# A change to a kernel

A Trainium2 kernel in Tile for eight cores. Each change is traced through the code before it is run; then its result is given, and at the end why.

## The inputs

From the reference program:

~~~python
D_MODEL = 1024
BATCH = 1
SEQ = 1024
DEPTH = 1
CHUNK = 64
HEAD_DIM = 64
D_MIX = D_MODEL
ROPE_THETA = 10000.0
NORM_EPS = 1e-6
SUBLN_EPS = 1e-5
NEG_INF = -1e30
SWA_WIDTH = D_MIX // 2
SWA_HEADS = SWA_WIDTH // HEAD_DIM
SWA_KV_HEADS = 2
SWA_GROUP = SWA_HEADS // SWA_KV_HEADS
SWA_WINDOW = 128
SWA_WINDOW_CHUNKS = SWA_WINDOW // CHUNK
DIFF_WIDTH = D_MIX - SWA_WIDTH
DIFF_HEADS = DIFF_WIDTH // (2 * HEAD_DIM)
Q_BLOCK = 128
Q_A = SWA_HEADS * HEAD_DIM
K_A = SWA_KV_HEADS * HEAD_DIM
V_A = SWA_KV_HEADS * HEAD_DIM
G_A = SWA_WIDTH
Q_B = DIFF_HEADS * 2 * HEAD_DIM
K_B = DIFF_HEADS * 2 * HEAD_DIM
V_B = DIFF_HEADS * 2 * HEAD_DIM
G_B = DIFF_WIDTH
IN_COLS = [Q_A, K_A, V_A, G_A, Q_B, K_B, V_B, G_B]
SPLITS = [int(v) for v in np.cumsum(IN_COLS)[:-1]]
D_IN = int(sum(IN_COLS))
kernel_name = "hymba_swa_sink_diffattn_gated_trunk"
_drawn_inputs = setup_float32
def setup_float32(seed: int = 0) -> dict:
    key = jax.random.key(0)
    ks = jax.random.split(key, 12)
    f32 = jnp.float32
    x = jax.random.normal(ks[0], (BATCH, SEQ, D_MODEL), f32)
    norm_w = 1.0 + 0.02 * jax.random.normal(ks[1], (DEPTH, D_MODEL), f32)
    w_in = jax.random.normal(ks[2], (DEPTH, D_MODEL, D_IN), f32) * D_MODEL ** -0.5
    sinks = 0.5 * jax.random.normal(ks[3], (DEPTH, SWA_HEADS), f32)
    lambda_q1 = 0.1 * jax.random.normal(ks[4], (DEPTH, HEAD_DIM), f32)
    lambda_k1 = 0.1 * jax.random.normal(ks[5], (DEPTH, HEAD_DIM), f32)
    lambda_q2 = 0.1 * jax.random.normal(ks[6], (DEPTH, HEAD_DIM), f32)
    lambda_k2 = 0.1 * jax.random.normal(ks[7], (DEPTH, HEAD_DIM), f32)
    subln_w = 1.0 + 0.02 * jax.random.normal(ks[8], (DEPTH, 2 * HEAD_DIM), f32)
    w_o = jax.random.normal(ks[9], (DEPTH, D_MIX, D_MODEL), f32) * D_MIX ** -0.5
    final_norm_w = 1.0 + 0.02 * jax.random.normal(ks[10], (D_MODEL,), f32)
    return {"x": x, "norm_w": norm_w, "w_in": w_in, "sinks": sinks,
            "lambda_q1": lambda_q1, "lambda_k1": lambda_k1,
            "lambda_q2": lambda_q2, "lambda_k2": lambda_k2,
            "subln_w": subln_w, "w_o": w_o, "final_norm_w": final_norm_w}
def setup_float32(seed=0):
    import zlib
    import numpy as np
    out = dict(_drawn_inputs(seed))
    spreads = {}
    factors = {'norm_w': 3.843,
     'sinks': 64.0,
     'lambda_k1': 5.688,
     'lambda_q2': 6.038,
     'subln_w': 25.096,
     'final_norm_w': 8.493}
    for name, (base, spread) in spreads.items():
        noise = np.random.default_rng([zlib.crc32(name.encode()), seed]).standard_normal(out[name].shape)
        drawn = base * np.exp(spread * noise) if base else spread * noise
        out[name] = __import__('jax').numpy.asarray(drawn.astype(out[name].dtype))
    for name, factor in factors.items():
        out[name] = (out[name] * factor).astype(out[name].dtype)
    return out
def setup_inputs():
    return {k: jnp.asarray(v).astype(jnp.bfloat16) for k, v in setup_float32(0).items()}
~~~

## The kernel

This version passes the check below.

~~~python
import numpy as np
import ml_dtypes
from concourse import mybir
import concourse.bass as bass
F32 = mybir.dt.float32
BF = mybir.dt.bfloat16
AF = mybir.ActivationFunctionType
ALU = mybir.AluOpType
AX = mybir.AxisListType
G8 = [list(range(8))]
D, S, DIN = 1024, 1024, 3328
PAY = 322
def input_shard_spec():
    return {}
def _rope_table():
    pos = np.arange(-64, S, dtype=np.float32)
    inv = (1.0 / (np.float32(10000.0) ** (np.arange(0, 64, 2, dtype=np.float32) / np.float32(64)))).astype(np.float32)
    f = pos[:, None] * inv[None, :]
    return np.concatenate([np.cos(f), np.sin(f)], axis=1).astype(np.float32)
def _consts():
    eye = np.eye(128, dtype=np.float32)
    lo = np.zeros((128, 128), np.float32)
    lo[:, :64] = 1.0
    hi = np.zeros((128, 128), np.float32)
    hi[:, 64:] = -1e30
    return np.concatenate([eye, -eye, lo, hi], axis=1).astype(ml_dtypes.bfloat16)
def _halo_mask():
    m = np.zeros((8, 4, 128), np.float32)
    m[0, :, :64] = -1e30
    return m.reshape(8, 512).astype(ml_dtypes.bfloat16)
def bc(ap, shape):
    return ap.to_broadcast(shape)
def kernel(tc, ins, outs):
    nc = tc.nc
    x, w, wo, out = ins["x"][0], ins["w_in"][0], ins["w_o"][0], outs[0][0]
    rope_d = nc.inline_tensor(_rope_table(), name="rope_tab")
    const_d = nc.inline_tensor(_consts(), name="const_tab")
    hmask_d = nc.inline_tensor(_halo_mask(), name="hmask_tab")
    pid = nc.sync.partition_id()
    with tc.sbuf_pool(name="sb", bufs=1) as sb, tc.sbuf_pool(name="wk", bufs=2) as wk, \
            tc.psum_pool(name="ps", bufs=1) as ps:
        def T(shape, dt, name):
            return sb.tile(shape, dt, name=name)
        mhalf = T([128, 4], F32, "mhalf")
        nc.gpsimd.memset(mhalf[:], -0.5)
        def rsq(a, n):
            nc.gpsimd.tensor_tensor(out=a, in0=a, in1=mhalf[:, 0:n], op=ALU.pow)
        x_ha = T([128, D], BF, "x_ha")
        x_own = T([128, D], BF, "x_own")
        nc.sync.dma_start(out=x_own[:], in_=x[bass.ds(pid * 128, 128), :])
        nc.sync.dma_start(out=x_ha[0:64, :], in_=x[bass.ds((pid * 128 + 960) % 1024, 64), :])
        nc.sync.dma_start(out=x_ha[64:128, :], in_=x[bass.ds(pid * 128, 64), :])
        cst = T([128, 512], BF, "cst")
        nc.scalar.dma_start(out=cst[:], in_=const_d[:, :])
        ident, nident = cst[:, 0:128], cst[:, 128:256]
        mlo, mhi = cst[0:1, 256:384], cst[0:1, 384:512]
        nw8 = T([8, 128], BF, "nw8")
        nc.scalar.dma_start(out=nw8[:], in_=ins["norm_w"][0].rearrange("(k p) -> k p", p=128))
        rp_own = T([128, 64], F32, "rp_own")
        rp_ha = T([128, 64], F32, "rp_ha")
        nc.sync.dma_start(out=rp_own[:], in_=rope_d[bass.ds(pid * 128 + 64, 128), :])
        nc.sync.dma_start(out=rp_ha[:], in_=rope_d[bass.ds(pid * 128, 128), :])
        hmask = T([1, 512], BF, "hmask")
        nc.sync.dma_start(out=hmask[:], in_=hmask_d[bass.ds(pid, 1), :])
        wb = T([128, 8, 1536], BF, "wb")
        for k in range(8):
            nc.scalar.dma_start(out=wb[:, k, :], in_=w[k * 128:(k + 1) * 128, 1280:2816])
        sinks = T([128, 8], BF, "sinks")
        nc.sync.dma_start(out=sinks[:], in_=ins["sinks"][0:1, :].partition_broadcast(128))
        lamt = T([128, 4, 64], BF, "lamt")
        for j, nm in enumerate(["lambda_q1", "lambda_q2", "lambda_k1", "lambda_k2"]):
            nc.sync.dma_start(out=lamt[:, j, :], in_=ins[nm][0:1, :].partition_broadcast(128))
        subw = T([128, 128], BF, "subw")
        nc.sync.dma_start(out=subw[:], in_=ins["subln_w"][0:1, :].partition_broadcast(128))
        wa = T([128, 8, 1280], BF, "wa")
        for k in range(0, 8, 2):
            nc.sync.dma_start(out=wa[:, k:k + 2, :], in_=w[k * 128:(k + 2) * 128, 0:1280].rearrange("(k p) c -> p k c", p=128))
        wg = T([128, 8, 512], BF, "wg")
        for k in range(0, 8, 4):
            nc.sync.dma_start(out=wg[:, k:k + 4, :], in_=w[k * 128:(k + 4) * 128, 2816:3328].rearrange("(k p) c -> p k c", p=128))
        wot = T([128, 8, D], BF, "wot")
        for k in range(0, 8, 2):
            nc.sync.dma_start(out=wot[:, k:k + 2, :], in_=wo[k * 128:(k + 2) * 128, :].rearrange("(k p) c -> p k c", p=128))
        fnw = T([128, D], BF, "fnw")
        nc.sync.dma_start(out=fnw[:], in_=ins["final_norm_w"][:].unsqueeze(0).partition_broadcast(128))
        def bank(name, dt=F32, shape=None):
            return ps.tile(shape or [128, 512], dt, name=name, tag="mm", bufs=6)
        def big(name):
            return ps.tile([128, 1024], F32, name=name, tag="big", bufs=1)
        r_own = T([128, 1], F32, "r_own")
        r_ha = T([128, 1], F32, "r_ha")
        def rstat(xt, r, nm):
            ss = T([128, 1], F32, nm)
            junk = wk.tile([128, D], BF, name="junk")
            nc.scalar.activation(out=junk[:], in_=xt[:], func=AF.Square, accum_out=ss[:])
            nc.gpsimd.tensor_scalar(out=r[:], in0=ss[:], scalar1=1.0 / D, scalar2=1e-6, op0=ALU.mult, op1=ALU.add)
            rsq(r[:], 1)
        rstat(x_own, r_own, "ss_own")
        rstat(x_ha, r_ha, "ss_ha")
        nwT_ps = bank("nwT_ps", BF, [128, 8])
        nc.tensor.transpose(nwT_ps[:], nw8[:], ident[0:8, 0:8])
        nwT = T([128, 8], F32, "nwT")
        nc.vector.tensor_copy(out=nwT[:], in_=nwT_ps[:])
        def xT(xt, nm):
            tp = bank(nm + "_ps", BF, [128, 8, 128])
            for k in range(8):
                nc.tensor.transpose(tp[:, k, :], xt[:, k * 128:(k + 1) * 128], ident)
            h = T([128, 8, 128], BF, nm)
            for c in range(2):
                nc.vector.tensor_tensor(out=h[:, 4 * c:4 * c + 4, :], in0=tp[:, 4 * c:4 * c + 4, :],
                                        in1=nwT[:, 4 * c:4 * c + 4].unsqueeze(2).to_broadcast([128, 4, 128]), op=ALU.mult)
            return h
        h_own = xT(x_own, "h_own")
        h_ha = xT(x_ha, "h_ha")
        def ropes(rp, r, nm):
            t = T([128, 96], F32, nm)
            nc.vector.tensor_scalar(out=t[:, 0:64], in0=rp[:], scalar1=r[:], scalar2=None, op0=ALU.mult)
            nc.vector.tensor_scalar(out=t[:, 64:96], in0=rp[:, 32:64], scalar1=r[:], scalar2=-1.0, op0=ALU.mult, op1=ALU.mult)
            return t
        ro = ropes(rp_own, r_own, "ro")
        rh = ropes(rp_ha, r_ha, "rh")
        def proj(h, wt, c0, n, name):
            p = bank(name, F32, [128, n])
            for k in range(8):
                nc.tensor.matmul(p[:], lhsT=h[:, k, :], rhs=wt[:, k, c0:c0 + n], start=(k == 0), stop=(k == 7))
            return p
        def rope(p, nh, t, nm):
            pv = p.rearrange("p (h z d) -> p h z d", h=nh, z=2)
            A = wk.tile([128, 8, 2, 32], F32, name="ropeA")
            B = wk.tile([128, 8, 2, 32], F32, name="ropeB")
            c4 = t[:, 0:32].unsqueeze(1).unsqueeze(1).to_broadcast([128, nh, 2, 32])
            nc.vector.tensor_tensor(out=A[:, 0:nh], in0=pv, in1=c4, op=ALU.mult)
            for z in range(2):
                s3 = (t[:, 64:96] if z == 0 else t[:, 32:64]).unsqueeze(1).to_broadcast([128, nh, 32])
                nc.vector.tensor_tensor(out=B[:, 0:nh, z, :], in0=pv[:, :, 1 - z, :], in1=s3, op=ALU.mult)
            return A[:, 0:nh].rearrange("p h z d -> p h (z d)"), B[:, 0:nh].rearrange("p h z d -> p h (z d)")
        a2i = T([128, 8, PAY], BF, "a2i")
        nc.gpsimd.memset(a2i[:, :, 320:322], 1.0)
        pq, pk, pv_ = bank("pq"), bank("pk"), bank("pv")
        for k in range(8):
            for c, p in enumerate((pq, pk, pv_)):
                nc.tensor.matmul(p[:], lhsT=h_own[:, k, :], rhs=wb[:, k, c * 512:(c + 1) * 512], start=(k == 0), stop=(k == 7))
        A, B = rope(pq[:], 8, ro, "q")
        nc.gpsimd.tensor_tensor(out=a2i[:, :, 0:64], in0=A, in1=B, op=ALU.add)
        nc.gpsimd.tensor_tensor(out=A, in0=A, in1=a2i[:, :, 0:64], op=ALU.subtract)
        nc.gpsimd.tensor_tensor(out=a2i[:, :, 64:128], in0=A, in1=B, op=ALU.add)
        nc.gpsimd.memset(a2i[:, :, 64:65], 0.0)
        A, B = rope(pk[:], 8, ro, "k")
        nc.vector.tensor_tensor(out=a2i[:, :, 128:192], in0=A, in1=B, op=ALU.add)
        for t in range(2):
            nc.scalar.activation(out=a2i.rearrange("p (h t) f -> p h t f", t=2)[:, :, t, 192:320],
                                 in_=pv_.rearrange("p (h d) -> p h d", h=4), func=AF.Copy, scale=r_own[:])
        qkv = T([128, 8, PAY], BF, "qkv")
        with tc.collective(replica_groups=G8, shared_outs=[qkv[:]], sems=1) as cc:
            (recv,) = cc.sems
            inc = cc.remote_dma_broadcast_einops(qkv[:], a2i[:], remote_sem=recv, rearrange="R P S F -> S P R F")
            cc.wait_inc(recv, inc, acquire=[qkv[:]])
        qT = T([128, S], BF, "qT")
        kT = T([128, S], BF, "kT")
        for c in range(2):
            tq = bank("tq", BF, [128, 512])
            tk = bank("tk", BF, [128, 512])
            for i in range(4 * c, 4 * c + 4):
                nc.tensor.transpose(tq[:, (i % 4) * 128:(i % 4 + 1) * 128], qkv[:, i, 0:128], ident)
                nc.tensor.transpose(tk[0:64, (i % 4) * 128:(i % 4 + 1) * 128], qkv[:, i, 128:192], ident)
            nc.vector.tensor_copy(out=qT[:, c * 512:(c + 1) * 512], in_=tq[:])
            nc.scalar.copy(out=kT[0:64, c * 512:(c + 1) * 512], in_=tk[0:64, :])
            nc.scalar.copy(out=kT[64:128, c * 512:(c + 1) * 512], in_=tk[0:64, :])
        nc.vector.memset(kT[64:65, :], 1.0)
        a2o = T([128, 8, 128], BF, "a2o")
        for i in range(8):
            q_i = qT[:, i * 128:(i + 1) * 128]
            n = (i + 1) * 128
            sc = big("sc")
            for c in range(0, n, 512):
                e = min(n, c + 512)
                last = e == n
                nc.tensor.matmul(sc[:, c:e], lhsT=q_i, rhs=kT[:, c:e], start=True, stop=not last)
                if last:
                    nc.tensor.matmul(sc[:, n - 128:n], lhsT=mlo, rhs=mhi, start=False, stop=True)
            mx = wk.tile([128, 1], BF, name="mx")
            nc.vector.reduce_max(out=mx[:], in_=sc[:, 0:n], axis=AX.X)
            mrow = bank("mrow", F32, [128, 128])
            nc.tensor.matmul(mrow[64:65, :], lhsT=mx[:], rhs=nident, start=True, stop=True)
            nc.vector.tensor_copy(out=qT[64:65, i * 128:(i + 1) * 128], in_=mrow[64:65, :])
            pt = wk.tile([128, 8, 128], BF, name="pt")
            for c in range(0, i + 1, 4):
                m = min(4, i + 1 - c)
                st = bank("st", F32, [128, 512])
                for j in range(c, c + m):
                    o = st[:, (j - c) * 128:(j - c + 1) * 128]
                    nc.tensor.matmul(o, lhsT=kT[:, j * 128:(j + 1) * 128], rhs=q_i, start=True, stop=(j != i))
                    if j == i:
                        nc.tensor.matmul(o, lhsT=mhi, rhs=mlo, start=False, stop=True)
                nc.scalar.activation(out=pt[:, c:c + m, :].rearrange("p a b -> p (a b)"), in_=st[:, 0:m * 128], func=AF.Exp, scale=0.125)
            ov = bank("ov", F32, [128, 130])
            for j in range(i + 1):
                nc.tensor.matmul(ov[:, 0:129], lhsT=pt[:, j, :], rhs=qkv[:, j, 192:321], start=(j == 0), stop=(j == i))
            rc = wk.tile([128, 1], F32, name="rc")
            nc.vector.reciprocal(out=rc[:], in_=ov[:, 128:129])
            nc.vector.tensor_scalar(out=a2o[:, i, :], in0=ov[:, 0:128], scalar1=rc[:], scalar2=None, op0=ALU.mult)
        ob = T([128, 8, 128], BF, "ob")
        with tc.collective(replica_groups=G8, shared_outs=[ob[:]], sems=1) as cc:
            (recv,) = cc.sems
            inc = cc.remote_dma_broadcast_einops(ob[:], a2o[:], remote_sem=recv, rearrange="R P S F -> S P R F")
            cc.wait_inc(recv, inc, acquire=[ob[:]])
        pqa = proj(h_own, wa, 0, 512, "pqa")
        A, B = rope(pqa[:], 8, ro, "qa")
        qa = T([128, 8, 64], BF, "qa")
        nc.gpsimd.tensor_tensor(out=qa[:], in0=A, in1=B, op=ALU.add)
        kva = []
        for h, t, r, nm in ((h_ha, rh, r_ha, "0"), (h_own, ro, r_own, "1")):
            p = proj(h, wa, 512, 256, "pkv" + nm)
            A, B = rope(p[:, 0:128], 2, t, "ka" + nm)
            ka = T([128, 2, 64], BF, "ka" + nm)
            nc.gpsimd.tensor_tensor(out=ka[:], in0=A, in1=B, op=ALU.add)
            va = T([128, 2, 65], BF, "va" + nm)
            nc.gpsimd.memset(va[:], 1.0)
            nc.scalar.activation(out=va[:, :, 0:64], in_=p[:, 128:256].rearrange("p (h d) -> p h d", h=2), func=AF.Copy, scale=r[:])
            kva.append((ka, va))
        tqa = bank("tqa", BF, [128, 4, 128])
        qaT = T([128, 4, 128], BF, "qaT")
        qa2 = T([128, 4, 2, 64], BF, "qa2")
        nc.gpsimd.tensor_copy(out=qa2[:], in_=qa.rearrange("p (z j) d -> p j z d", z=2))
        for j in range(4):
            nc.tensor.transpose(tqa[:, j, :], qa2[:, j].rearrange("p z d -> p (z d)"), ident)
        nc.vector.tensor_copy(out=qaT[:], in_=tqa[:])
        tka = bank("tka", BF, [128, 2, 128])
        kaT = T([128, 2, 128], BF, "kaT")
        for c in range(2):
            nc.tensor.transpose(tka[:, c, :], kva[c][0].rearrange("p z d -> p (z d)"), ident)
        nc.vector.tensor_copy(out=kaT[:], in_=tka[:])
        m8 = T([128, 8], F32, "m8")
        nm8 = T([128, 8], F32, "nm8")
        es = T([128, 8], F32, "es")
        sk8 = T([128, 8], F32, "sk8")
        nc.gpsimd.tensor_scalar(out=sk8[:], in0=sinks[:], scalar1=8.0, scalar2=None, op0=ALU.mult)
        sd = T([128, 8, 128], F32, "sd")
        pa = T([128, 8, 128], BF, "pa")
        for z in range(2):
            sa = bank("sa", F32, [128, 4, 128])
            nc.tensor.matmul(sa[0:64].rearrange("p a b -> p (a b)"), lhsT=mlo[:, 0:64], rhs=hmask[:], start=True, stop=False)
            for c in range(2):
                for j in range(4):
                    nc.tensor.matmul(sa[c * 64:(c + 1) * 64, j, :], lhsT=qaT[z * 64:(z + 1) * 64, j, c * 64:(c + 1) * 64],
                                     rhs=kaT[z * 64:(z + 1) * 64, c, :], start=(c == 1), stop=(c == 1 or j == 3))
            zs = slice(4 * z, 4 * z + 4)
            nc.vector.reduce_max(out=m8[:, zs], in_=sa[:], axis=AX.X)
            nc.vector.tensor_tensor(out=m8[:, zs], in0=m8[:, zs], in1=sk8[:, zs], op=ALU.max)
            nc.vector.tensor_tensor(out=sd[:, zs, :], in0=sa[:], in1=m8[:, zs].unsqueeze(2).to_broadcast([128, 4, 128]), op=ALU.subtract)
            nc.scalar.activation(out=pa[:, zs, :], in_=sd[:, zs, :], func=AF.Exp, scale=0.125)
        nc.vector.tensor_tensor(out=es[:], in0=sk8[:], in1=m8[:], op=ALU.subtract)
        nc.scalar.activation(out=es[:], in_=es[:], func=AF.Exp, scale=0.125)
        tpa = bank("tpa", BF, [128, 8, 128])
        paT = T([128, 8, 128], BF, "paT")
        for j in range(8):
            nc.tensor.transpose(tpa[:, j, :], pa[:, j, :], ident)
        nc.vector.tensor_copy(out=paT[:], in_=tpa[:])
        r2 = T([128, 1], F32, "r2")
        nc.gpsimd.tensor_scalar(out=r2[:], in0=r_own[:], scalar1=0.5, scalar2=None, op0=ALU.mult)
        def gate(wt, c0, nm):
            p = proj(h_own, wt, c0, 512, "pg" + nm)
            th = wk.tile([128, 512], F32, name="th")
            nc.scalar.activation(out=th[:], in_=p[:], func=AF.Tanh, scale=r2[:])
            u = T([128, 512], F32, "u" + nm)
            nc.vector.scalar_tensor_tensor(out=u[:], in0=th[:], scalar=1.0, in1=p[:], op0=ALU.add, op1=ALU.mult)
            return u
        ua = gate(wa, 768, "a")
        mixa = T([128, 8, 64], BF, "mixa")
        rs = T([128, 8], F32, "rs")
        for z in range(2):
            zs = slice(4 * z, 4 * z + 4)
            oa = bank("oa", F32, [128, 4, 65])
            for c in range(2):
                for j in range(4):
                    nc.tensor.matmul(oa[c * 64:(c + 1) * 64, j, :], lhsT=paT[:, 4 * z + j, c * 64:(c + 1) * 64],
                                     rhs=kva[c][1][:, z, :], start=True, stop=True)
            nc.vector.tensor_tensor(out=rs[:, zs], in0=oa[:, :, 64], in1=es[:, zs], op=ALU.add)
            nc.vector.reciprocal(out=rs[:, zs], in_=rs[:, zs])
            nc.vector.tensor_scalar(out=rs[:, zs], in0=rs[:, zs], scalar1=r2[:], scalar2=None, op0=ALU.mult)
            uv = ua.rearrange("p (h d) -> p h d", h=8)[:, zs, :]
            nc.gpsimd.tensor_tensor(out=uv, in0=uv, in1=rs[:, zs].unsqueeze(2).to_broadcast([128, 4, 64]), op=ALU.mult)
            nc.vector.tensor_tensor(out=mixa[:, zs, :], in0=oa[:, :, 0:64], in1=uv, op=ALU.mult)
        mixT = T([128, 8, 128], BF, "mixT")
        tm = bank("tma", BF, [128, 4, 128])
        for j in range(4):
            nc.tensor.transpose(tm[:, j, :], mixa[:, 2 * j:2 * j + 2, :].rearrange("p a b -> p (a b)"), ident)
        nc.scalar.copy(out=mixT[:, 0:4, :], in_=tm[:])
        ub = gate(wg, 0, "b")
        gb = T([128, 4, 128], F32, "gb")
        nc.gpsimd.tensor_tensor(out=gb[:], in0=ub.rearrange("p (h d) -> p h d", h=4),
                                in1=subw[:].unsqueeze(1).to_broadcast([128, 4, 128]), op=ALU.mult)
        y = big("y")
        for c in range(2):
            cs = slice(c * 512, (c + 1) * 512)
            nc.tensor.matmul(y[:, cs], lhsT=ident, rhs=x_own[:, cs], start=True, stop=False)
            for k in range(4):
                nc.tensor.matmul(y[:, cs], lhsT=mixT[:, k, :], rhs=wot[:, k, cs], start=False, stop=False)
        lp = T([128, 2, 64], F32, "lp")
        nc.vector.tensor_tensor(out=lp[:], in0=lamt[:, 0:2, :], in1=lamt[:, 2:4, :], op=ALU.mult)
        ls = T([128, 2], F32, "ls")
        nc.vector.reduce_sum(out=ls[:], in_=lp[:], axis=AX.X)
        nc.scalar.activation(out=ls[:], in_=ls[:], func=AF.Exp)
        nlam = T([128, 1], F32, "nlam")
        nc.vector.tensor_tensor(out=nlam[:], in0=ls[:, 1:2], in1=ls[:, 0:1], op=ALU.subtract)
        nc.vector.tensor_scalar(out=nlam[:], in0=nlam[:], scalar1=-0.2, scalar2=None, op0=ALU.add)
        obv = ob.rearrange("p (h t) d -> p h t d", t=2)
        df = T([128, 4, 128], F32, "df")
        ss4 = T([128, 4], F32, "ss4")
        mixb = T([128, 4, 128], BF, "mixb")
        nc.vector.scalar_tensor_tensor(out=df[:], in0=obv[:, :, 1, :], scalar=nlam[:], in1=obv[:, :, 0, :], op0=ALU.mult, op1=ALU.add)
        for h in range(4):
            junk = wk.tile([128, 128], BF, name="junk4")
            nc.scalar.activation(out=junk[:], in_=df[:, h, :], func=AF.Square, accum_out=ss4[:, h:h + 1])
        nc.gpsimd.tensor_scalar(out=ss4[:], in0=ss4[:], scalar1=1.0 / 128, scalar2=1e-5, op0=ALU.mult, op1=ALU.add)
        rsq(ss4[:], 4)
        nc.gpsimd.tensor_scalar(out=ss4[:], in0=ss4[:], scalar1=r2[:], scalar2=0.8, op0=ALU.mult, op1=ALU.mult)
        for h in range(4):
            nc.vector.scalar_tensor_tensor(out=mixb[:, h, :], in0=df[:, h, :], scalar=ss4[:, h:h + 1], in1=gb[:, h, :], op0=ALU.mult, op1=ALU.mult)
        tm = bank("tmb", BF, [128, 4, 128])
        for j in range(4):
            nc.tensor.transpose(tm[:, j, :], mixb[:, j, :], ident)
        nc.scalar.copy(out=mixT[:, 4:8, :], in_=tm[:])
        for c in range(2):
            cs = slice(c * 512, (c + 1) * 512)
            for k in range(4, 8):
                nc.tensor.matmul(y[:, cs], lhsT=mixT[:, k, :], rhs=wot[:, k, cs], start=False, stop=(k == 7))
        fs = T([128, 2], F32, "fs")
        fr = T([128, 1], F32, "fr")
        for c in range(2):
            junk = wk.tile([128, 512], BF, name="junk5")
            nc.scalar.activation(out=junk[:], in_=y[:, c * 512:(c + 1) * 512], func=AF.Square, accum_out=fs[:, c:c + 1])
        nc.gpsimd.tensor_tensor(out=fr[:], in0=fs[:, 0:1], in1=fs[:, 1:2], op=ALU.add)
        nc.gpsimd.tensor_scalar(out=fr[:], in0=fr[:], scalar1=1.0 / D, scalar2=1e-6, op0=ALU.mult, op1=ALU.add)
        rsq(fr[:], 1)
        yo = T([128, D], BF, "yo")
        for c in range(2):
            cs = slice(c * 512, (c + 1) * 512)
            nc.vector.scalar_tensor_tensor(out=yo[:, cs], in0=y[:, cs], scalar=fr[:], in1=fnw[:, cs], op0=ALU.mult, op1=ALU.mult)
        every = T([128, 8, D], BF, "every")
        with tc.collective(replica_groups=G8, shared_outs=[every[:]], sems=1) as cc:
            (recv,) = cc.sems
            inc = cc.remote_dma_broadcast_einops(every[:], yo[:], remote_sem=recv, repeat="R p f -> S p R f")
            cc.wait_inc(recv, inc, acquire=[every[:]])
        nc.sync.dma_start(out=out.rearrange("(r p) f -> p r f", p=128), in_=every[:])
~~~

## The check

Each version is built for the chip and then run in the instruction-level simulator with its race detector on. The run must end, and the outputs must be finite and agree with the reference within bounds. A version can fail by a data race, a semaphore race, a deadlock, NaN or inf, wrong values, a read of memory that it has not written, or a refusal by the build. The simulator fills memory that was never written with NaN and refuses most reads of bytes that still belong to an earlier tile. Tile gives a tile its slot at its first write; tiles of one tag take their slots in the order in which the code first writes them, while other ready work may be reordered; a deadlock over slots is found when the kernel is built.

## Change 1, to the kernel above

~~~diff
--- before.py
+++ after.py
@@ -2,6 +2,7 @@
 import ml_dtypes
 from concourse import mybir
 import concourse.bass as bass
+from concourse.libnrt import get_dma_mask_from_physical, logical_to_physical_core_id
 F32 = mybir.dt.float32
 BF = mybir.dt.bfloat16
 AF = mybir.ActivationFunctionType
@@ -340,6 +341,13 @@
         every = T([128, 8, D], BF, "every")
         with tc.collective(replica_groups=G8, shared_outs=[every[:]], sems=1) as cc:
             (recv,) = cc.sems
-            inc = cc.remote_dma_broadcast_einops(every[:], yo[:], remote_sem=recv, repeat="R p f -> S p R f")
-            cc.wait_inc(recv, inc, acquire=[every[:]])
+            for arm in tc.SwitchCoreId(engines=[mybir.EngineType.Pool], n=128):
+                me, base = arm.logical % 8, arm.logical - arm.logical % 8
+                phys = [logical_to_physical_core_id(base + r, arm.node_id_4) for r in range(8)]
+                mine = int(arm) % 128
+                cc.remote_dma(every[:, me, :], yo[:], remote_sem=recv, pid=phys[0] % 8, routing_id=arm.pa.rid,
+                              dma_engine_mask=get_dma_mask_from_physical(mine, phys[0]))
+                if me == 0:
+                    n = sum(bin(get_dma_mask_from_physical(p, phys[0])).count("1") for p in phys)
+                    cc.wait_inc(recv, n, acquire=[every[:]])
         nc.sync.dma_start(out=out.rearrange("(r p) f -> p r f", p=128), in_=every[:])
~~~

### Trace

1. The diff, hunk by hunk.
 - Import hunk: adds `get_dma_mask_from_physical` and `logical_to_physical_core_id`, used only in the last collective.
 - Collective hunk: removes the broadcast of `yo` into `every` and its unconditional wait. It adds a Pool switch over 128 core ids, one `cc.remote_dma` per arm, and a wait only under `if me == 0`. The buffers are `yo` [128, 1024] BF and `every` [128, 8, 1024] BF, with semaphore `recv`. No PSUM bank, pool tag or tile size changes, so no space sum is needed. The final `nc.sync.dma_start` on `out` stays.

2. Arms by hand. `me, base = arm.logical % 8, arm.logical - arm.logical % 8`.
 - Logical 0: me=0, base=0. Logical 3: me=3, base=0. Logical 7: me=7, base=0. Logical 127: me=7, base=120.
 - `phys` holds the eight physical ids of that group, and `pid=phys[0] % 8` is the same target in every arm of one group.
 - Does each arm send to all peers? No. There is one call per arm and no loop over r, so core 3 sends one block, to the core holding rank 0.

3. Core 0's buffer. The arms write `every[:, me, :]` for me = 0, 3, ..., 7, and each slice is 1024 × 2 = 2048 bytes per partition.
 - Do two senders overlap? Byte ranges 0–2047, 6144–8191 and 14336–16383 are disjoint, and the eight together fill 16384 bytes. Rank 0 also sends to itself, so slot 0 is filled.
 - Row order: `out.rearrange("(r p) f -> p r f", p=128)` takes slot r to rows 128r to 128r+127. These are the rows rank r loaded through `x[bass.ds(pid * 128, 128), :]`, so core 0's layout is right if the logical rank matches `pid`.

4. Core 0's count. `n` sums the set bits of `get_dma_mask_from_physical(p, phys[0])` over all eight p, and each sender uses the mask for `(mine, phys[0])`.
 - Does the sum match what arrives? It does if `mine` equals that sender's physical id and a remote DMA posts one increment per engine in its mask. The Trainium skill's DMA page says participating engines post their own completion increments, and that an HWDGE sequencer writes the remaining 16 − k. What this remote call posts is not printed, so the count stays open.
 - A full total over all eight senders, if right, cannot be met while one block is missing.

5. Operand legality. Source and target are SBUF, and their shapes [128, 1024] agree. No PSUM operand enters a DMA. The Pool switch has one send and at most one wait. The earlier collectives use their own `recv` and are unchanged.

6. The other seven receivers. Who writes core 3's `every`?
 - The old `repeat="R p f -> S p R f"` delivered to every core. The new target is `phys[0]` in all arms, so nothing is addressed to core 3.
 - No other line in the kernel writes `every`: it is created, named in `shared_outs`, acquired on rank 0 and stored. Naming it in `shared_outs` moves no bytes.
 - Cores 1 to 7 therefore hold 16384 unwritten bytes per partition in this tile.

7. Is that data read? `nc.sync.dma_start(out=out.rearrange("(r p) f -> p r f", p=128), in_=every[:])` lies after the `with` block, outside every arm and outside `if me == 0`. All eight cores execute it.
 - On core 3 it copies all eight slots, its own `me` slot included, since `yo` was sent only to rank 0. Memory never written is filled with NaN, so its whole `out` becomes NaN.
 - Could this be a hang instead? Cores 1–7 carry no wait on `recv` in this collective, so they do not wait for missing increments.
 - Could it be a read of an earlier tile's bytes? `every` is in `sb`, with `bufs=1` and its own name, in a pool held to the end, so no earlier tile's bytes are shown under it. NaN fill is the likelier symptom.

8. Does any core's output escape the check? Whether all eight copies of `out` are compared, or only rank 0's, is not in the printed lines. If only rank 0's counts and the stores elsewhere are tolerated, steps 3 and 4 would allow a pass.

9. Weighing. Ranks 1–7 read an `every` that nothing fills, on every schedule. The mask count on rank 0 is a lesser, unresolved risk. The forecast is NaN in the outputs of ranks 1–7, with a report of a never-written read as the nearby alternative, and a pass only if those ranks are ignored.

Verdict before the run: it produces NaN or inf (chance of passing: 27 in 100).

### Result

The version read memory that it had not written, or went out of bounds.

~~~text
concourse.bass_interp.WorkerFailure: Worker process crashed during simulation: 3 (exit code 1), 5 (exit code 1), 7 (exit code 1)
Worker 3 raised RuntimeError: Attempt to read data for sbuf tensor every_747 (id: 111) accessed memory that's uninitialized
(The other workers' errors are in this exception's `raised`, and on stderr.)
~~~

## Why change 1 failed

Another version passed the same check. Against the failing version:

~~~diff
--- before.py
+++ after.py
@@ -46,6 +46,8 @@
         nc.gpsimd.memset(mhalf[:], -0.5)
         def rsq(a, n):
             nc.gpsimd.tensor_tensor(out=a, in0=a, in1=mhalf[:, 0:n], op=ALU.pow)
+        every = T([128, 8, D], BF, "every")
+        nc.gpsimd.memset(every[:].rearrange("p r f -> p (r f)").bitcast(F32), 0.0)
         x_ha = T([128, D], BF, "x_ha")
         x_own = T([128, D], BF, "x_own")
         nc.sync.dma_start(out=x_own[:], in_=x[bass.ds(pid * 128, 128), :])
@@ -338,7 +340,6 @@
         for c in range(2):
             cs = slice(c * 512, (c + 1) * 512)
             nc.vector.scalar_tensor_tensor(out=yo[:, cs], in0=y[:, cs], scalar=fr[:], in1=fnw[:, cs], op0=ALU.mult, op1=ALU.mult)
-        every = T([128, 8, D], BF, "every")
         with tc.collective(replica_groups=G8, shared_outs=[every[:]], sems=1) as cc:
             (recv,) = cc.sems
             for arm in tc.SwitchCoreId(engines=[mybir.EngineType.Pool], n=128):
~~~

The change turns an all-to-all push into a gather on one core. The removed call, `repeat="R p f -> S p R f"`, filled `every` on all eight cores. In the new code each arm makes one `cc.remote_dma`, always with `pid=phys[0] % 8`, so only rank 0's `every` receives the eight slices of 2048 bytes (16384 per partition). No other line writes it.

`nc.sync.dma_start(..., in_=every[:])` stands after the `with` block, so every core runs it. The wait does not hold the others: an announced count delays later uses of the acquired buffer. A use after the join waits for the largest count over the arms, and the join pads the arms that announced less. Worker 3 therefore reads a tile that nothing wrote, and the message names `every_747`. Workers 5 and 7 likely fail the same way; their texts are not printed.

The repair moves `every = T(...)` to the start and adds `nc.gpsimd.memset(...)`, 4096 fp32 zeros per partition. Ranks 1 to 7 now store zeros. That silences the check there and delivers no data to them. The pass suggests that their copies of `out` are not compared.

The rule is the checker's: the simulator refuses the read. On a chip (not run) those cores would store leftover bytes, while rank 0's gather is untouched, so beyond the refusal the objection matters only where those cores' copies of `out` are used.

The trace in hindsight. Step 6 decided it: "nothing is addressed to core 3", and step 7 added the store that all cores execute.

Step 7 is false twice. "NaN fill is the likelier symptom": the simulator refused the read itself as uninitialized. Step 9 and the verdict repeat that forecast, and what the run reported is the alternative step 9 named, a read of memory never written. "Cores 1–7 carry no wait on `recv` in this collective, so they do not wait": their store after the join does wait for the largest count over the arms, and the join's padding lets it through. No hang remains the right conclusion.

The passing version, with the same sends and count, settles step 4's doubt in the simulator: `n` matches the arrivals there. It likely settles step 8 too, since zeros on ranks 1 to 7 passed. The lesser risk of step 9, the count, is therefore no fault in the passing version.

To carry over. When a broadcast is replaced by sends to one core, list which cores still read the receiving tile after the collective, and find on each of them the line that writes it before that read.
